# A change to a kernel

A Trainium2 kernel in Tile for eight cores. Each change is traced through the code before it is run; then its result is given, and at the end why.

## The inputs

From the reference program:

~~~python
D_MODEL = 2048
BATCH = 1
SEQ = 256
DEPTH = 1
N_HEADS = 8
HEAD_DIM = 128
N_KV_HEADS = 2
ATTN_WIDTH = N_HEADS * HEAD_DIM
KV_WIDTH = N_KV_HEADS * HEAD_DIM
IDX_HEADS = 16
IDX_DIM = 64
TOPK_MAX = 256
Q_BLOCK = 128
N_BUCKETS = 32
MAX_DISTANCE = 128
POOL_WINDOWS = (2, 4, 8, 16)
N_POOL_GROUPS = 4
POOL_WIDTH = 1024
POOL_GROUP = POOL_WIDTH // N_POOL_GROUPS
PEER_HEADS = 8
PEER_KEYS = 128
PEER_QDIM = 256
PEER_TOPK = 16
N_EXPERTS = PEER_KEYS * PEER_KEYS
PEER_CHUNK = 128
EPS = 1e-6
NEG = -1e30
SPLITS = (ATTN_WIDTH, KV_WIDTH, KV_WIDTH, IDX_HEADS * IDX_DIM, IDX_DIM, IDX_HEADS, POOL_WIDTH, D_MODEL, D_MODEL)
IN_WIDTH = sum(SPLITS)
kernel_name = 'hybrid_dsa_pool_peer_block'
_drawn_inputs = setup_float32
def setup_float32(seed: int = 0) -> dict:
    key = jax.random.key(0)
    ks = jax.random.split(key, 20)
    f32 = jnp.float32
    nrm = lambda k, shape, s: jax.random.normal(k, shape, f32) * s
    return {
        'x': nrm(ks[0], (BATCH, SEQ, D_MODEL), 1.0),
        'c': nrm(ks[1], (BATCH, D_MODEL), 1.0),
        'w_ada': nrm(ks[2], (DEPTH, D_MODEL, 6 * D_MODEL), 0.5 * D_MODEL ** -0.5),
        'b_ada': nrm(ks[3], (DEPTH, 6 * D_MODEL), 0.01),
        'g_norm1': 1.0 + nrm(ks[4], (DEPTH, D_MODEL), 0.05),
        'g_norm2': 1.0 + nrm(ks[5], (DEPTH, D_MODEL), 0.05),
        'w_in': nrm(ks[6], (DEPTH, D_MODEL, IN_WIDTH), D_MODEL ** -0.5),
        'g_q': 1.0 + nrm(ks[7], (DEPTH, HEAD_DIM), 0.05),
        'g_k': 1.0 + nrm(ks[8], (DEPTH, HEAD_DIM), 0.05),
        'rel_bias': nrm(ks[9], (N_BUCKETS, N_HEADS), 0.5),
        'pool_w': nrm(ks[10], (DEPTH, N_POOL_GROUPS, POOL_GROUP, POOL_GROUP), POOL_GROUP ** -0.5),
        'pool_scale': 1.0 + nrm(ks[11], (DEPTH, POOL_WIDTH), 0.05),
        'w_attn_br': nrm(ks[12], (DEPTH, ATTN_WIDTH, D_MODEL), ATTN_WIDTH ** -0.5),
        'w_pool_br': nrm(ks[13], (DEPTH, POOL_WIDTH, D_MODEL), POOL_WIDTH ** -0.5),
        'w_out': nrm(ks[14], (DEPTH, D_MODEL, D_MODEL), D_MODEL ** -0.5),
        'w_peer_q': nrm(ks[15], (DEPTH, D_MODEL, PEER_HEADS * PEER_QDIM), D_MODEL ** -0.5),
        'peer_keys': nrm(ks[16], (DEPTH, PEER_HEADS, 2, PEER_KEYS, PEER_QDIM // 2), (PEER_QDIM // 2) ** -0.5),
        'peer_u': nrm(ks[17], (DEPTH, N_EXPERTS, D_MODEL), D_MODEL ** -0.5),
        'peer_v': nrm(ks[18], (DEPTH, N_EXPERTS, D_MODEL), PEER_HEADS ** -0.5),
    }
def setup_float32(seed=0):
    import zlib
    import numpy as np
    out = dict(_drawn_inputs(seed))
    spreads = {}
    factors = {'b_ada': 5.24,
     'g_norm1': 4.403,
     'g_norm2': 15.885,
     'g_q': 8.0,
     'g_k': 8.0,
     'rel_bias': 3.022,
     'pool_scale': 6.214}
    for name, (base, spread) in spreads.items():
        noise = np.random.default_rng([zlib.crc32(name.encode()), seed]).standard_normal(out[name].shape)
        drawn = base * np.exp(spread * noise) if base else spread * noise
        out[name] = __import__('jax').numpy.asarray(drawn.astype(out[name].dtype))
    for name, factor in factors.items():
        out[name] = (out[name] * factor).astype(out[name].dtype)
    return out
def setup_inputs():
    return {k: jnp.asarray(v).astype(jnp.bfloat16) for k, v in setup_float32(0).items()}
~~~

## The kernel

This version passes the check below. Parts that the changes do not touch are left out, as marked.

~~~python
import math
import ml_dtypes
import numpy as np
import concourse.bass as bass
from concourse import mybir
F32 = mybir.dt.float32
BF16 = mybir.dt.bfloat16
U32 = mybir.dt.uint32
ALU = mybir.AluOpType
ACTF = mybir.ActivationFunctionType
AX = mybir.AxisListType
GROUPS = [list(range(8))]
EPS = 1e-6
ZP = 272
DEPTH = 4
def input_shard_spec():
    c = ("core_a", "core_b", "hbm")
    return {
        "w_attn_br": (None, None, c),
        "w_pool_br": (None, None, c),
        "w_out": (None, None, c),
        "w_peer_q": (None, None, c),
# ... lines 23 to 29 left out
def _bucket(dist):
    n = np.maximum(dist, 0)
    nf = np.maximum(n, 1).astype(np.float32)
    large = 16 + (np.log(nf / np.float32(16)) / math.log(8) * 16).astype(np.int32)
    return np.where(n < 16, n, np.minimum(large, 31))
def _tables():
    k = np.arange(512)
    onehot = (_bucket(255 - k)[None, :] == np.arange(32)[:, None]).astype(ml_dtypes.bfloat16)
    q, s = np.arange(256)[:, None], np.arange(256)[None, :]
    causal = np.where(s <= q, 0.0, -1e30).astype(np.float32)
    band = np.zeros((8, 256, 256), np.float32)
    for r in range(8):
        w = (2, 4, 8, 16)[r // 2]
        for t in range(256):
            st = max(t + 1 - w, 0)
            band[r, st : t + 1, t] = np.float32(1.0) / np.float32(t + 1 - st)
            band[r, t, t] -= 1.0
    eye = np.eye(128, dtype=np.float32)
    sel = np.zeros((128, 2, 96), np.float32)
    for r in range(8):
        for t in range(2):
            sel[r * 16 + np.arange(16), t, 32 + t * 16 + np.arange(16)] = 1.0
    pair = np.eye(16, dtype=np.float32).reshape(16, 8, 2).transpose(1, 0, 2).copy()
    return onehot, causal, band, np.concatenate([eye, eye[::-1]], 1), pair, sel.reshape(128, 192)
def kernel(tc, ins, outs):
    nc = tc.nc
    out = outs[0]
    onehot_np, causal_np, band_np, eye_np, pair_np, sel_np = _tables()
    onehot_d = nc.inline_tensor(onehot_np, name="tb_onehot")
    causal_d = nc.inline_tensor(causal_np, name="tb_causal")
# ... lines 60 to 63 left out
    toep_d = nc.dram_tensor("toep_scratch", [1, 512], BF16)
    pid = nc.sync.partition_id()
    vpid = nc.vector.partition_id()
    apid = nc.scalar.partition_id()
    from contextlib import ExitStack, nullcontext
    with ExitStack() as es:
        P = es.enter_context(tc.tile_pool(name="persist", bufs=1))
        W = es.enter_context(tc.tile_pool(name="work", bufs=2))
        PS = es.enter_context(tc.tile_pool(name="ps", bufs=3, space=bass.MemoryType.PSUM))
        FI = es.enter_context(tc.tile_pool(name="fi", bufs=2, space=bass.MemoryType.PSUM))
        TU = es.enter_context(tc.tile_pool(name="tu", bufs=2, space=bass.MemoryType.PSUM))
        TR = es.enter_context(tc.tile_pool(name="tr", bufs=1, space=bass.MemoryType.PSUM))
        def mmt():
            return PS.tile([128, 512], F32, name="mm", tag="mm")
        def fit():
            return FI.tile([128, 512], F32, name="fi", tag="fi")
        def p(name, shape, dt=F32):
            return P.tile(shape, dt, name=name)
        def f256(name, shape=(128, 256)):
            return W.tile(list(shape), F32, name=name, tag="f256", bufs=7)
        def g256(name, shape=(128, 256)):
            return W.tile(list(shape), F32, name=name, tag="g256", bufs=3)
        R = es.enter_context(tc.tile_pool(name="overlay", bufs=1))
        sizes = {F32: 4, BF16: 2, U32: 4}
        mid = [92672]
        def ov(off, name, shape, dt=F32, bufs=1):
            return R.tile(shape, dt, name=name, offset=off, bufs=bufs)
        def md(name, shape, dt=F32):
            n = int(np.prod(shape[1:])) * sizes[dt]
            t = ov(mid[0], name, shape, dt)
            mid[0] += -(-n // 32) * 32
            assert mid[0] <= 119296, mid[0]
            return t
        def after(d, op):
            tc.add_manual_dep(
                d.ins, op.ins.name,
                mybir.DependencyInfo(mybir.DependencyClass.Sync, mybir.DependencyReason.DATA),
                reason="behind an exchange",
            )
        bulkq = []
        def bulk(out, in_):
            with tc.issue_after(bulkq[-1].ins) if bulkq else nullcontext():
                d = nc.sync.dma_start(out=out, in_=in_)
            if len(bulkq) >= DEPTH:
                tc.add_manual_dep(
                    d.ins, bulkq[-DEPTH].ins.name,
                    mybir.DependencyInfo(mybir.DependencyClass.Sync, mybir.DependencyReason.DATA),
                    reason="bounded load queue",
                )
            bulkq.append(d)
        def bulk_j(dst, src, n=4):
            m = dst.shape[1] // n
            for i in range(n):
                bulk(dst[:, i * m : i * m + m, :], src[:, i * m : i * m + m, :])
        m1_all = p("m1_all", [128, 8, 4])
        EB = 143872
# ... lines 120 to 129 left out
        ) as cc:
            sems = iter(cc.sems)
            def bcast(dst, src, **kw):
                s = next(sems)
                n0 = len(nc.cur_bb.bb.instructions)
                inc = cc.remote_dma_broadcast_einops(dst, src, remote_sem=s, **kw)
                trig = nc.cur_bb.bb.instructions[-1]
                assert len(nc.cur_bb.bb.instructions) > n0
                cc.wait_inc(s, inc, acquire=[dst])
                return trig
# ... lines 140 to 155 left out
            ioti = W.tile([128, 128], mybir.dt.int32, name="ioti", tag="sw")
# ... lines 157 to 160 left out
            def load_ada(m, t):
                bulk_j(t, wada[:, :, bass.ds(pid * 256 + 2048 * m, 256)])
                return t
            def ada_buf(i):
                return ov(76288 + 8192 * (i % 2), f"ada{i}", [128, 16, 256], BF16)
            oh = p("oh", [32, 512], BF16)
            nc.gpsimd.dma_start(out=oh[:], in_=onehot_d[:, :])
            relb = p("relb", [32, 1], BF16)
            with nc.allow_non_contiguous_dma(reason="one column"):
                nc.gpsimd.dma_start(out=relb[:], in_=ins["rel_bias"][:, :])
            prow = p("prow", [128, 128], BF16)
            nc.vector.memset(prow[:], 0.0)
            bada = ins["b_ada"][0].rearrange("(m c) -> m c", m=6)
            for h in range(2):
                nc.sync.dma_start(out=prow[h * 6 : h * 6 + 6, :], in_=bada[:, bass.ds(pid * 256 + 128 * h, 128)])
            nc.gpsimd.dma_start(out=prow[12:28, :], in_=ins["g_norm1"][0].rearrange("(j p) -> j p", p=128))
            nc.gpsimd.dma_start(out=prow[30:31, :], in_=ins["pool_scale"][:, :])
            nc.gpsimd.dma_start(out=prow[31:32, :], in_=ins["g_q"][:, :])
            nc.gpsimd.dma_start(out=prow[32:33, :], in_=ins["g_k"][:, :])
            nc.sync.dma_start(
                out=prow[28:30, :], in_=ins["g_norm2"][0].rearrange("(j p) -> j p", p=128)[bass.ds(pid * 2, 2), :]
            )
            adas = {0: load_ada(0, ada_buf(0)), 1: load_ada(1, ada_buf(1))}
            win = ins["w_in"][0].rearrange("(j p) c -> p j c", p=128)
            wi = ov(16384, "wi", [128, 16, 208], BF16)
            bulk(wi[:, :, 128:208], win[:, :, 2560:2640])
            bulk_j(wi[:, :, 0:128], win[:, :, bass.ds(pid * 128 + 1536, 128)])
            n_m1 = len(bulkq) - 2
            pair = p("pair", [128, 2])
            nc.sync.dma_start(out=pair[64:80, :], in_=pair_d[bass.ds(pid, 1), :, :].rearrange("o p c -> (o p) c"))
            wq = ov(23040, "wq", [128, 16, 256], BF16)
            wv = ov(31232, "wv", [128, 16, 256], BF16)
            bulk_j(wq[:, :, 128:256], win[:, :, bass.ds((pid // 4) * 128 + 1024, 128)])
            bulk_j(wv[:, :, 0:128], win[:, :, bass.ds((pid // 4) * 128 + 1280, 128)])
            bulk_j(wq[:, :, 0:128], win[:, :, bass.ds(pid * 128, 128)])
            bulk_j(wv[:, :, 128:256], win[:, :, bass.ds(pid * 128 + 2640, 128)])
            with tc.issue_after(bulkq[-1].ins):
                pw = p("pw", [128, 2, 128], BF16)
                nc.sync.dma_start(out=pw[:], in_=ins["pool_w"][0, 0].rearrange("(t p) e -> p t e", p=128))
                x_own = md("x_own", [128, 2, 256], BF16)
                nc.sync.dma_start(
                    out=x_own[:], in_=ins["x"][0].rearrange("(t p) d -> p t d", p=128)[:, :, bass.ds(pid * 256, 256)]
                )
                cau = p("cau", [64, 128])
                for hf in range(2):
                    for t in range(2):
                        nc.sync.dma_start(
                            out=cau[hf * 32 + t * 16 : hf * 32 + t * 16 + 16, :],
                            in_=causal_d[bass.ds(pid * 16 + 128 * t, 16), hf * 128 : hf * 128 + 128],
                        )
                sel = p("sel", [128, 2, 96])
                nc.sync.dma_start(out=sel[:], in_=sel_d[:, :].rearrange("p (t q) -> p t q", t=2))
                band = md("band", [128, 2, 256])
                nc.sync.dma_start(out=band[:], in_=band_d[bass.ds(pid, 1), :, :].rearrange("o (t p) c -> p (o t) c", p=128))
            uview = ins["peer_u"][0].rearrange("(b p) d -> p b d", p=128)
            uns = {}
            def load_u(b):
                uns[b] = W.tile([128, 2048], BF16, name="un", tag="un", bufs=4)
                for i in range(2):
                    bulk(uns[b][:, i * 1024 : i * 1024 + 1024], uview[:, b, i * 1024 : i * 1024 + 1024])
            wg = ov(43520, "wg", [128, 16, 512], BF16)
            bulk_j(wg[:, :, 0:256], win[:, :, bass.ds(pid * 256 + 3664, 256)])
            bulk_j(wg[:, :, 256:512], win[:, :, bass.ds(pid * 256 + 5712, 256)])
            wab = ov(119296, "wab", [128, 8, 256], BF16)
            wpb = ov(123392, "wpb", [128, 8, 256], BF16)
# ... lines 226 to 229 left out
            bulk_j(wo, ins["w_out"][0].rearrange("(k p) c -> p k c", p=128))
            n_mk = len(bulkq) - 4
            adas[2] = load_ada(2, ada_buf(2))
            adas[4] = load_ada(4, ov(16384, "ada4", [128, 16, 256], BF16))
            adas[3] = load_ada(3, ov(24576, "ada3", [128, 16, 256], BF16))
            bulk_j(wpq, ins["w_peer_q"][0].rearrange("(k p) c -> p k c", p=128))
            kn = p("kn", [128, 2, 128], BF16)
            bulk(kn, ins["peer_keys"][0, 0].rearrange("t n d -> n t d"))
            for b in range(3):
                load_u(b)
            n_z = len(bulkq) - 6
            cf = p("cf", [128, 16])
            cf_act = nc.scalar.activation(cf[:], c_sb[:], ACTF.Silu)
            warm = p("warm", [128, 1])
            with tc.issue_after(cf_act.ins):
                nc.scalar.activation(warm[:], ones[:, 0:1], ACTF.Sqrt)
            cs = p("cs", [128, 16, 2], BF16)
# ... lines 247 to 250 left out
            def ada_part(ms, ps):
                for m in ms:
                    for h in range(2):
                        o = (h * 6 + m) * 2
                        for j in range(16):
                            lastmm[0] = nc.tensor.matmul(
                                ps[:, o : o + 2], adas[m][:, j, h * 128 : h * 128 + 128], cs[:, j, :],
                                start=(j == 0), stop=(j == 15),
                            )
                lo, n = min(ms), len(ms)
                psv = ps[:, 0:24].rearrange("p (h m u) -> p h m u", h=2, m=6)[:, :, lo : lo + n, :]
                dst = mod[:].rearrange("p (h m) -> p h m", h=2)[:, :, lo : lo + n]
                bb = pt[:, 0:12].rearrange("p (h m) -> p h m", h=2)[:, :, lo : lo + n]
                tmp = W.tile([128, 2, n], F32, name="adat", tag="adat")
                nc.vector.tensor_tensor(tmp[:], bb, psv[:, :, :, 0], ALU.add)
                nc.vector.tensor_add(dst, tmp[:], psv[:, :, :, 1])
            junk = ov(59904, "junk", [128, 2048], BF16)
            ssx = p("ssx", [128, 3])
            junk2 = ov(64000, "junk2", [128, 2048], BF16)
            nc.scalar.activation(junk[:], x_nat[:, 0, :], ACTF.Square, accum_out=ssx[:, 0:1])
            nc.vector.tensor_tensor_reduce(
                junk2[:, 0:1024], x_nat[:, 1, 0:1024], x_nat[:, 1, 0:1024], 1.0, 0.0, ALU.mult, ALU.add,
                accum_out=ssx[:, 1:2],
            )
            nc.scalar.activation(junk2[:, 1024:2048], x_nat[:, 1, 1024:2048], ACTF.Square, accum_out=ssx[:, 2:3])
            nc.vector.tensor_add(ssx[:, 1:2], ssx[:, 1:2], ssx[:, 2:3])
            rst = p("rst", [128, 2])
            nc.vector.tensor_scalar(rst[:], ssx[:, 0:2], 1.0 / 2048, EPS, ALU.mult, ALU.add)
            nc.scalar.activation(rst[:], rst[:], ACTF.Sqrt)
            nc.vector.reciprocal(rst[:], rst[:])
            rbp = mmt()
            for t in range(2):
                dg = W.tile([128, 128], F32, name="dg", tag="dg")
                dg_op = nc.vector.tensor_scalar_mul(dg[:], ident, rst[:, t : t + 1])
                rb_last = nc.tensor.matmul(rbp[:, t * 128 : t * 128 + 128], ones[:], dg[:], start=True, stop=True)
            rb = p("rb", [128, 256])
            rb_act = nc.scalar.copy(rb[:], rbp[:, 0:256])
            pt_ps = TR.tile([128, 128], BF16, name="trp", tag="tr")
            with tc.issue_after(rb_last.ins):
                nc.tensor.transpose(pt_ps[:], prow[:], identb[:])
            pt = p("pt", [128, 33])
            with tc.issue_after(dg_op.ins):
                nc.vector.tensor_copy(pt[:], pt_ps[:, 0:33])
            ps = fit()
            with tc.issue_after(rb_last.ins):
                nc.tensor.matmul(ps[0:1, 0:512], relb[:], oh[:], start=True, stop=True)
            trow = W.tile([1, 512], BF16, name="trow", tag="eq", bufs=1)
            with tc.issue_after(rb_act.ins):
                nc.scalar.copy(trow[:], ps[0:1, 0:512])
            nc.gpsimd.dma_start(out=toep_d[:, :], in_=trow[:])
            def keep_warm(anchor, n):
                ps = fit()
                with tc.issue_after(anchor.ins):
                    for i in range(n):
                        nc.tensor.matmul(ps[:], identb[:], iot8[:, 0:64, :], start=True, stop=True)
            ada_ps = mmt()
            ada_part([0], ada_ps)
# ... lines 308 to 321 left out
            for h in range(2):
                am = W.tile([128, 1], F32, name="am", tag="am")
                am_op = nc.vector.tensor_tensor(am[:], a1ps[h][:, 0:1], pt[:, h * 6 + 1 : h * 6 + 2], ALU.add)
                m1_copy = nc.vector.tensor_tensor(m1[:, 2 * h + 1 : 2 * h + 2], a1ps[h][:, 1:2], am[:], ALU.add)
            after(bulkq[n_m1], am_op)
            m1_trig = bcast(m1_all[:], m1[:], repeat="R p f -> S p R f")
            bias = md("bias", [128, 2, 256], BF16)
# ... lines 329 to 335 left out
            for j0 in range(0, 16, 4):
                tp = TU.tile([128, 4, 256], BF16, name="trx", tag="tu")
# ... lines 338 to 381 left out
            iw_ps = TR.tile([128, 2, 2], F32, name="iwp", tag="tr")
# ... lines 383 to 402 left out
            def emit_u(b, anchor, split=True, act_after=None):
                ut_b = ov(4096 * b, f"uT{b}", [128, 16, 128], BF16)
                for half in range(2):
                    tp = TU.tile([128, 8, 128], BF16, name="tru", tag="tu")
                    with tc.issue_after(anchor.ins):
                        for k in range(8):
                            kk = half * 8 + k
                            last = nc.tensor.transpose(tp[:, k, :], uns[b][:, kk * 128 : kk * 128 + 128], identb[:])
                    dst = ut_b[:, half * 8 : half * 8 + 8, :]
                    if half and split:
                        nc.vector.tensor_copy(dst, tp[:])
                    else:
                        with tc.issue_after(act_after.ins) if act_after else nullcontext():
                            nc.scalar.copy(dst, tp[:])
                uT[b] = ut_b
                return last
            uT = {}
            def colmajor(wt, c0, srcs):
                ps = fit()
                n = len(srcs) * 16
                i = 0
                for j in range(16):
                    for src in srcs:
                        lastmm[0] = nc.tensor.matmul(
                            ps[:, 0:256], wt[:, j, c0 : c0 + 128], src[:, j, :], start=(i == 0), stop=(i == n - 1)
                        )
                        i += 1
                return ps
# ... lines 431 to 457 left out
            for j in range(16):
                kv_last = nc.tensor.matmul(
                    vps[:, 0:64], wv[:, j, 0:128], hq[:, 0, j, :], start=(j == 0), stop=(j == 15)
                )
            v_snd = md("v_snd", [128, 64], BF16)
            nc.scalar.copy(v_snd[:], vps[:, 0:64])
            bcast(v_all[:], v_snd[:], repeat="R p t -> S p R t")
            raw, rn = head_norm(kps, 64, 1, "k", fit())
            k_snd = md("k_snd", [128, 64])
            nc.gpsimd.tensor_tensor(k_snd[:], raw[:], rn[:, 0:64], ALU.mult)
            k_trig = bcast(k_all[:], k_snd[:], repeat="R p t -> S p R t")
            scm = md("scm", [64, 128])
            sc_ps = mmt()
            def select_matmuls(anchor):
                for i in range(4):
                    hf, t = i // 2, i % 2
                    with tc.issue_after(anchor.ins):
                        last = nc.tensor.matmul(
                            sc_ps[0:64, 0:128], sel[:, t, 32 - 32 * hf : 96 - 32 * hf],
                            sc_all[:, t, hf * 128 : hf * 128 + 128], start=(i == 0), stop=(i == 3),
                        )
                return last
            q_ps = fit()
            q_half = None
            for i in range(32):
                src, j = (hh, hl)[i % 2], i // 2
                with tc.issue_after((q_half or kv_last).ins) if i in (0, 16) else nullcontext():
                    q_last = nc.tensor.matmul(
                        q_ps[:, 0:256], wq[:, j, 0:128], src[:, j, :], start=(i == 0), stop=(i == 31)
                    )
                if i == 15:
                    q_half = q_last
                    sel_last = select_matmuls(q_half)
                    q_half = sel_last
            plf = md("plf", [128, 2, 128])
            plf_ps = []
            def pool_part(t):
                ps = fit()
                for j in range(16):
                    last = nc.tensor.matmul(
                        ps[:, 0:128], hh[:, j, t * 128 : t * 128 + 128], wv[:, j, 128:256],
                        start=(j == 0), stop=(j == 15),
                    )
                plf_ps.append(ps)
                return last
            with tc.issue_after(q_last.ins):
                p0_last = pool_part(0)
            kT_ = md("kfull", [128, 4, 64])
            vT_ = md("vfull", [128, 4, 64], BF16)
            kT_copy = nc.scalar.copy(kT_[:], k_all[:, bass.ds(apid // 4 * 4, 4), :])
            with tc.issue_after(kT_copy.ins):
              vT_copy = nc.scalar.copy(vT_[:], v_all[:, bass.ds(apid // 4 * 4, 4), :])
            qraw, qrn = head_norm(q_ps, 256, 0, "q", mmt(), p0_last, vT_copy)
            q_norm = norm_mm[0].ins
            with tc.issue_after(k_trig):
                nc.gpsimd.tensor_tensor(qraw[:], qraw[:], qrn[:], ALU.mult)
            with tc.issue_after(rn_act[0].ins):
                nc.scalar.activation(warm[:], epsc[:], ACTF.Exp)
            xo = md("xo", [128, 2, 256])
            tpx = TU.tile([128, 2, 256], BF16, name="trxo", tag="tu")
            with tc.issue_after(kv_last.ins):
                for h in range(2):
                    for t in range(2):
                        nc.tensor.transpose(
                            tpx[:, h, t * 128 : t * 128 + 128], x_own[:, t, h * 128 : h * 128 + 128], identb[:]
                        )
            nc.scalar.copy(xo[:], tpx[:])
            nc.vector.tensor_tensor(scm[:], sc_ps[0:64, 0:128], cau[:], ALU.add)
            cur = scm
            m8 = p("m8", [64, 8, 8])
            for i in range(8):
                nc.vector.max(m8[:, i, :], cur[:])
                if i < 7:
                    nxt = W.tile([64, 128], F32, name="scw", tag="f256", bufs=7)
# ... lines 532 to 560 left out
            def gate(i, anchor, act_after=None):
                with tc.issue_after(anchor.ins):
                    ps = colmajor(wg, i * 128, (hh,))
                gate_last.append(lastmm[0])
                with tc.issue_after(act_after.ins) if act_after else nullcontext():
                    gate_act[0] = nc.scalar.activation(sg[:, i, :], ps[:, 0:256], ACTF.Tanh, scale=0.5)
            v_sb = md("v_sb", [128, 2, 128], BF16)
            tpv = TR.tile([128, 2, 128], BF16, name="trv", tag="tr")
# ... lines 569 to 582 left out
            for t in range(2):
                ps = lps[t]
                lg = f256("lg")
                mx = W.tile([128, 1], F32, name="mx", tag="mx")
# ... lines 587 to 593 left out
                sm = W.tile([128, 1], F32, name="sm", tag="sm")
# ... lines 595 to 599 left out
            for t in range(2):
                pe, sm = pes[t]
                nc.vector.reciprocal(sm[:], sm[:])
                pb = W.tile([128, 256], BF16, name="pb", tag="pb")
                nc.vector.tensor_scalar_mul(pb[:], pe[:], sm[:])
                tp = TR.tile([128, 2, 128], BF16, name="trp2", tag="tr")
# ... lines 606 to 644 left out
        ) as cc:
# ... lines 646 to 680 left out
            def wo_part(h, dh):
                for k in range(8):
                    last = nc.tensor.matmul(
                        wps[h][:, 0:256], wo[:, k * 2 + dh, h * 128 : h * 128 + 128], mg_all[:, dh, k, :],
                        start=(dh + k == 0), stop=(dh * 8 + k == 15),
                    )
                return last
# ... lines 688 to 692 left out
            with tc.issue_after(mg_add.ins):
                nc.vector.memset(zh[:, :, 256:ZP], 0.0)
                nc.vector.tensor_copy(zh[:, :, 256], modv[:, :, 3])
            wo_last = lastmm[0]
            for h in range(2):
                with tc.issue_after(wo_last.ins):
                    wo_last = wo_part(h, 1)
                ps = wps[h]
                nc.vector.scalar_tensor_tensor(
                    x1[:, h, :], ps[:, 0:256], gth[:, h : h + 1], xo[:, h, :], ALU.mult, ALU.add
                )
                nc.scalar.activation(zh[:, h, 0:256], x1[:, h, :], ACTF.Copy, scale=a2[:, h : h + 1])
                bcast(zh_all[:, h], zh[:, h, :], repeat="R p t -> S p R t")
                sq = f256("sq2")
                sq_act = nc.scalar.activation(sq[:], x1[:, h, :], ACTF.Square)
                sqs.append(sq)
            ss_ps = mmt()
            for h in range(2):
                nc.tensor.matmul(ss_ps[0:1, 0:256], ones[:, 0:1], sqs[h][:], start=(h == 0), stop=(h == 1))
            ss_snd = ov(EB + 9728, "ss_snd", [1, 256])
            after(bulkq[n_z], sq_act)
            nc.vector.tensor_copy(ss_snd[:], ss_ps[0:1, 0:256])
            bcast(ss_all[:], ss_snd[:], repeat="R p t -> S (R p) t")
            pqT = ov(EB + 3072, "pqT", [128, 2, 256])
            with tc.issue_after(sq_act.ins):
                nc.scalar.activation(warm[:], epsc[:], ACTF.Abs_reciprocal_sqrt)
            kT = p("kT", [128, 2, 128])
            tpk = TU.tile([128, 2, 128], BF16, name="trk", tag="tu")
            with tc.issue_after(wo_last.ins):
                for i in range(2):
                    nc.tensor.transpose(tpk[:, i, :], kn[:, i, :], identb[:])
            with tc.issue_after(sq_act.ins):
                nc.scalar.copy(kT[:], tpk[:])
            pps = [mmt(), mmt()]
            def pq_part(h, i):
                for r in range(8):
                    last = nc.tensor.matmul(
                        pps[i][:, 0:257], wpq[:, r * 2 + h, i * 128 : i * 128 + 128], zh_all[:, h, r, 0:257],
                        start=(h + r == 0), stop=(h * 8 + r == 15),
                    )
                return last
            pq_part(0, 0)
            pq_part(0, 1)
            pq_last = pq_part(1, 0)
            r2_ps = fit()
            r2_mm = nc.tensor.matmul(r2_ps[:, 0:256], ones[0:8, :], ss_all[:], start=True, stop=True)
            r2 = ov(EB + 8704, "r2", [128, 256])
            nc.scalar.activation(r2[:], r2_ps[:, 0:256], ACTF.Abs_reciprocal_sqrt, bias=epsc[:], scale=1.0 / 2048)
            with tc.issue_after(r2_mm.ins):
                pq_last = pq_part(1, 1)
            for i in range(2):
                ps = pps[i]
                nc.vector.tensor_tensor(pqT[:, i, :], ps[:, 0:256], r2[:], ALU.mult)
                bc = W.tile([128, 1], F32, name="bc", tag="bc")
                nc.vector.tensor_copy(bc[:], ps[:, 256:257])
                nc.vector.tensor_scalar_add(pqT[:, i, :], pqT[:, i, :], bc[:])
            ls_snd = ov(EB + 7168, "ls_snd", [16, 3, 256], BF16)
            for t in range(2):
                ps = mmt()
# ... lines 752 to 756 left out
                sb = f256("sub", [128, 2, 128])
                nc.scalar.copy(sb[:], ps[:, 0:256].rearrange("p (i n) -> p i n", i=2))
                v16 = W.tile([128, 2, 16], F32, name="v16", tag="v16")
                i16 = W.tile([128, 2, 16], U32, name="i16", tag="i16")
# ... lines 761 to 763 left out
                for i in range(2):
                    s2 = W.tile([128, 128], F32, name="sw", tag="sw")
# ... lines 766 to 779 left out
                b16 = W.tile([128, 16], F32, name="b16", tag="b16")
                p16 = W.tile([128, 16], U32, name="p16", tag="p16")
# ... lines 782 to 787 left out
                ab = W.tile([128, 2, 16], U32, name="ab", tag="ab")
                nc.vector.tensor_scalar(ab[:, 0, :], p16[:], 4, None, ALU.logical_shift_right)
                nc.vector.tensor_scalar(ab[:, 1, :], p16[:], 15, None, ALU.bitwise_and)
                abf = W.tile([128, 2, 16], F32, name="abf", tag="abf")
                nc.vector.tensor_copy(abf[:], ab[:])
                i16f = W.tile([128, 2, 16], F32, name="i16f", tag="i16f")
                nc.vector.tensor_copy(i16f[:], i16[:])
                lst = W.tile([128, 3, 16], BF16, name="lst", tag="lst")
                eq = W.tile([128, 2, 16, 16], F32, name="eq", tag="eq", bufs=1)
# ... lines 797 to 799 left out
                nc.vector.tensor_tensor(
                    eq[:], eq[:], i16f[:].unsqueeze(2).to_broadcast([128, 2, 16, 16]), ALU.mult
                )
                with nc.allow_low_precision(reason="whole numbers below 128"):
                    nc.vector.reduce_sum(lst[:, 0:2, :], eq[:], axis=AX.X)
                nb = W.tile([128, 1], F32, name="nb", tag="nb")
                nc.vector.tensor_scalar_mul(nb[:], b16[:, 0:1], -1.0)
                ge = W.tile([128, 16], F32, name="ge", tag="ge")
                gs = W.tile([128, 1], F32, name="gs", tag="gs")
# ... lines 809 to 811 left out
                tp = TR.tile([16, 3, 128], BF16, name="trl", tag="tr")
                for i in range(3):
                    nc.tensor.transpose(tp[:, i, :], lst[:, i, :], identb[:])
                nc.vector.tensor_copy(ls_snd[:, :, t * 128 : t * 128 + 128], tp[:])
            bcast(ls_all[:], ls_snd[:], rearrange="R k l (S t) -> S (R k) l t")
        g_all = ov(119296, "g_all", [128, 8, 16, 32], BF16)
        pieces = ((0, 0, 256), (1, 0, 128), (1, 128, 128))
        po_red = [
            ov((127488, 131584, 133632)[i], f"po_red{i}", [128, 8, n], BF16) for i, (h, t0, n) in enumerate(pieces)
        ]
        out_all = [
            ov((135680, 139776, 141824)[i], f"out_all{i}", [128, n // 128, 8, 128], BF16)
            for i, (h, t0, n) in enumerate(pieces)
        ]
        with tc.collective(
            replica_groups=GROUPS, sems=7, shared_outs=[g_all[:]] + [t[:] for t in po_red] + [t[:] for t in out_all]
        ) as cc:
            sems = iter(cc.sems)
            g_snd = ov(100864, "g_snd", [128, 8, 16, 32], BF16)
            for t0 in range(0, 32, 8):
                A1 = ov(109056, "A1", [128, 128, 8], BF16, bufs=2)
                A2 = ov(113152, "A2", [128, 128, 8], BF16, bufs=2)
                def lrow(l):
                    return ls_all[:, l, t0 : t0 + 8].unsqueeze(1).to_broadcast([128, 128, 8])
                nc.vector.tensor_tensor(A2[:], iot8[:], lrow(1), ALU.is_equal)
                nc.vector.tensor_tensor(A1[:], iot8[:], lrow(0), ALU.is_equal)
                nc.vector.tensor_tensor(A1[:], A1[:], lrow(2), ALU.mult)
                for u in range(2):
                    ps = fit()
                    for t in range(4):
                        nc.tensor.matmul(
                            ps[:, t * 128 : t * 128 + 128], A2[:, :, u * 4 + t], A1[:, :, u * 4 + t],
                            start=True, stop=True,
                        )
                    nc.scalar.copy(
                        g_snd[:].rearrange("p s i t -> p (s i) t")[:, :, t0 + u * 4 : t0 + u * 4 + 4],
                        ps[:].rearrange("p (t n) -> p n t", t=4),
                    )
            bcast(g_all[:], g_snd[:], rearrange="R p S i t -> S p R i t")
            aT = ov(92672, "aT", [128, 16, 256], BF16)
            for b in range(3, 16):
                load_u(b)
                if b == 8:
                    adas[5] = load_ada(5, ov(82944, "ada5", [128, 16, 256], BF16))
            for b in range(6):
                emit_u(b, pq_last, split=b < 3)
            uT_mm = []
            for b in range(16):
                if b >= 1 and b + 5 < 16:
                    emit_u(b + 5, uT_mm[-1], split=False)
                if b == 8:
                    with tc.issue_after(uT_mm[-1].ins):
                        ada_part([5], fit())
                    uT_mm.append(lastmm[0])
                ps = mmt()
                with tc.issue_after(uT_mm[-1].ins) if uT_mm else nullcontext():
                    for h in range(2):
                        for r in range(8):
# ... lines 870 to 872 left out
                            )
                uT_mm.append(um)
                ub = W.tile([128, 1], F32, name="ub", tag="ub")
                nc.vector.tensor_copy(ub[:], ps[:, 256:257])
                ut = g256("ut")
                nc.vector.tensor_tensor(ut[:], ps[:, 0:256], r2[:], ALU.mult)
                nc.scalar.activation(aT[:, b, :], ut[:], ACTF.Gelu, bias=ub[:])
            vview = ins["peer_v"][0].rearrange("(b p) d -> p b d", p=128)
            vb = {}
            order = (12, 13, 14, 15, 0, 1, 2, 3, 4, 5, 6, 7, 8, 9, 10, 11)
            for b in order:
                off = 4096 * b if b < 12 else 74240 + 4096 * (b - 12)
                vb[b] = ov(off, f"v{b}", [128, 8, 2, 128], BF16)
                bulk(vb[b][:].rearrange("p r h c -> p (r h c)"), vview[:, b, :])
            gt_ps = fit()
            for h in range(2):
                dg = W.tile([128, 128], F32, name="dg2", tag="dg")
                nc.vector.tensor_scalar_mul(dg[:], ident, modv[:, h, 5:6])
                nc.tensor.matmul(gt_ps[:, h * 128 : h * 128 + 128], ones[:], dg[:], start=True, stop=True)
            gtb = ov(118272, "gtb", [128, 256])
            nc.scalar.copy(gtb[:], gt_ps[:, 0:256])
            x1_ps = fit()
            for t in range(2):
                for h in range(2):
                    nc.tensor.transpose(
                        x1_ps[:, t * 256 + h * 128 : t * 256 + h * 128 + 128], x1[:, h, t * 128 : t * 128 + 128], ident
                    )
            x1t = ov(EB + 5120, "x1t", [128, 2, 256])
            nc.scalar.copy(x1t[:], x1_ps[:].rearrange("p (t c) -> p t c", t=2))
            for b in order:
                nc.vector.tensor_mul(
                    aT[:, b, :].rearrange("p (r t) -> p r t", r=8), aT[:, b, :].rearrange("p (r t) -> p r t", r=8),
                    g_all[:, :, b, :],
                )
            held = []
            for i, (h, t0, n) in enumerate(pieces):
                snd = ov((109056, 113152, 115200)[i], f"po_snd{i}", [128, 8, n], BF16)
                for r in range(8):
                    ps = mmt()
                    with tc.issue_after(sum_last.ins) if i and r >= 5 else nullcontext():
                        for q, b in enumerate(order):
                            nc.tensor.matmul(
                                ps[:, 0:n], vb[b][:, r, h, :], aT[:, b, t0 : t0 + n], start=(q == 0), stop=(q == 15)
                            )
                    if r % 2:
                        evac = nc.vector.tensor_copy(snd[:, r, :], ps[:, 0:n])
                    else:
                        nc.scalar.copy(snd[:, r, :], ps[:, 0:n])
                bcast(po_red[i][:], snd[:], rearrange="R p S t -> S p R t")
                nt = n // 128
                o_fin = ov((117248, 117760, 118016)[i], f"o_fin{i}", [128, nt, 128], BF16)
                fps = FI.tile([128, nt, 128], F32, name="fin", tag="fi")
                for t in range(nt):
                    for r in range(8):
                        sum_last = nc.tensor.matmul(
                            fps[:, t, :], po_red[i][:, r, t * 128 : t * 128 + 128], identb[:],
                            start=(r == 0), stop=(r == 7),
                        )
                    tmp = f256("fint", [128, 128])
                    nc.vector.tensor_tensor(tmp[:], fps[:, t, :], gtb[:, h * 128 : h * 128 + 128], ALU.mult)
                    nc.vector.tensor_add(
                        o_fin[:, t, :], tmp[:], x1t[:, t0 // 128 + t, h * 128 : h * 128 + 128]
                    )
                bcast(out_all[i][:], o_fin[:], repeat="R p t c -> S p t R c")
                for d in held:
                    tc.add_manual_dep(
                        d.ins, evac.ins.name,
                        mybir.DependencyInfo(mybir.DependencyClass.Sync, mybir.DependencyReason.DATA),
                        reason="after the last exchange has started",
                    )
                held = []
                for t in range(nt):
                    lo = t0 + t * 128
                    d = nc.sync.dma_start(
                        out=out[0][lo : lo + 128, :].rearrange("p (r h c) -> p r h c", r=8, h=2)[:, :, h, :],
                        in_=out_all[i][:, t, :, :],
                    )
                    if i == 1:
                        held.append(d)
~~~

## The check

Each version is built for the chip and then run in the instruction-level simulator with its race detector on. The run must end, and the outputs must be finite and agree with the reference within bounds. A version can fail by a data race, a semaphore race, a deadlock, NaN or inf, wrong values, a read of memory that it has not written, or a refusal by the build. The simulator fills memory that was never written with NaN and refuses most reads of bytes that still belong to an earlier tile. Tile gives a tile its slot at its first write; tiles of one tag take their slots in the order in which the code first writes them, while other ready work may be reordered; a deadlock over slots is found when the kernel is built.

## Change 1, to the kernel above

~~~diff
--- before.py
+++ after.py
@@ -50,7 +50,7 @@
         for t in range(2):
             sel[r * 16 + np.arange(16), t, 32 + t * 16 + np.arange(16)] = 1.0
     pair = np.eye(16, dtype=np.float32).reshape(16, 8, 2).transpose(1, 0, 2).copy()
-    return onehot, causal, band, np.concatenate([eye, eye[::-1]], 1), pair, sel.reshape(128, 192)
+    return onehot, causal, band.astype(ml_dtypes.bfloat16), np.concatenate([eye, eye[::-1]], 1), pair, sel.reshape(128, 192)
 def kernel(tc, ins, outs):
     nc = tc.nc
     out = outs[0]
@@ -197,10 +197,6 @@
             with tc.issue_after(bulkq[-1].ins):
                 pw = p("pw", [128, 2, 128], BF16)
                 nc.sync.dma_start(out=pw[:], in_=ins["pool_w"][0, 0].rearrange("(t p) e -> p t e", p=128))
-                x_own = md("x_own", [128, 2, 256], BF16)
-                nc.sync.dma_start(
-                    out=x_own[:], in_=ins["x"][0].rearrange("(t p) d -> p t d", p=128)[:, :, bass.ds(pid * 256, 256)]
-                )
                 cau = p("cau", [64, 128])
                 for hf in range(2):
                     for t in range(2):
@@ -210,7 +206,7 @@
                         )
                 sel = p("sel", [128, 2, 96])
                 nc.sync.dma_start(out=sel[:], in_=sel_d[:, :].rearrange("p (t q) -> p t q", t=2))
-                band = md("band", [128, 2, 256])
+                band = md("band", [128, 2, 256], BF16)
                 nc.sync.dma_start(out=band[:], in_=band_d[bass.ds(pid, 1), :, :].rearrange("o (t p) c -> p (o t) c", p=128))
             uview = ins["peer_u"][0].rearrange("(b p) d -> p b d", p=128)
             uns = {}
@@ -237,7 +233,7 @@
             bulk(kn, ins["peer_keys"][0, 0].rearrange("t n d -> n t d"))
             for b in range(3):
                 load_u(b)
-            n_z = len(bulkq) - 6
+            n_z = len(bulkq) - 7
             cf = p("cf", [128, 16])
             cf_act = nc.scalar.activation(cf[:], c_sb[:], ACTF.Silu)
             warm = p("warm", [128, 1])
@@ -291,6 +287,9 @@
             pt = p("pt", [128, 33])
             with tc.issue_after(dg_op.ins):
                 nc.vector.tensor_copy(pt[:], pt_ps[:, 0:33])
+            x_own = md("x_own", [128, 2, 256], BF16)
+            with tc.issue_after(rb_act.ins):
+                nc.scalar.copy(x_own[:], x_nat[:, :, bass.ds(apid * 256, 256)])
             ps = fit()
             with tc.issue_after(rb_last.ins):
                 nc.tensor.matmul(ps[0:1, 0:512], relb[:], oh[:], start=True, stop=True)
@@ -489,7 +488,7 @@
                     q_half = q_last
                     sel_last = select_matmuls(q_half)
                     q_half = sel_last
-            plf = md("plf", [128, 2, 128])
+            plf = md("plf", [128, 2, 128], BF16)
             plf_ps = []
             def pool_part(t):
                 ps = fit()
@@ -723,6 +722,15 @@
                     nc.tensor.transpose(tpk[:, i, :], kn[:, i, :], identb[:])
             with tc.issue_after(sq_act.ins):
                 nc.scalar.copy(kT[:], tpk[:])
+            x1_ps = fit()
+            for t in range(2):
+                for h in range(2):
+                  with tc.issue_after(wo_last.ins):
+                    nc.tensor.transpose(
+                        x1_ps[:, t * 256 + h * 128 : t * 256 + h * 128 + 128], x1[:, h, t * 128 : t * 128 + 128], ident
+                    )
+            x1t = ov(EB + 5120, "x1t", [128, 2, 256])
+            nc.scalar.copy(x1t[:], x1_ps[:].rearrange("p (t c) -> p t c", t=2))
             pps = [mmt(), mmt()]
             def pq_part(h, i):
                 for r in range(8):
@@ -815,16 +823,17 @@
                 nc.vector.tensor_copy(ls_snd[:, :, t * 128 : t * 128 + 128], tp[:])
             bcast(ls_all[:], ls_snd[:], rearrange="R k l (S t) -> S (R k) l t")
         g_all = ov(119296, "g_all", [128, 8, 16, 32], BF16)
-        pieces = ((0, 0, 256), (1, 0, 128), (1, 128, 128))
+        pieces = ((0, 0, 256), (1, 0, 128), (1, 128, 64), (1, 192, 64))
         po_red = [
-            ov((127488, 131584, 133632)[i], f"po_red{i}", [128, 8, n], BF16) for i, (h, t0, n) in enumerate(pieces)
+            ov((127488, 131584, 133632, 134656)[i], f"po_red{i}", [128, 8, n], BF16)
+            for i, (h, t0, n) in enumerate(pieces)
         ]
         out_all = [
-            ov((135680, 139776, 141824)[i], f"out_all{i}", [128, n // 128, 8, 128], BF16)
+            ov((135680, 139776, 141824, 143872)[i], f"out_all{i}", [min(n, 128), -(-n // 128), 8, 128], BF16)
             for i, (h, t0, n) in enumerate(pieces)
         ]
         with tc.collective(
-            replica_groups=GROUPS, sems=7, shared_outs=[g_all[:]] + [t[:] for t in po_red] + [t[:] for t in out_all]
+            replica_groups=GROUPS, sems=9, shared_outs=[g_all[:]] + [t[:] for t in po_red] + [t[:] for t in out_all]
         ) as cc:
             sems = iter(cc.sems)
             g_snd = ov(100864, "g_snd", [128, 8, 16, 32], BF16)
@@ -853,12 +862,12 @@
                 load_u(b)
                 if b == 8:
                     adas[5] = load_ada(5, ov(82944, "ada5", [128, 16, 256], BF16))
-            for b in range(6):
+            for b in range(4):
                 emit_u(b, pq_last, split=b < 3)
             uT_mm = []
             for b in range(16):
-                if b >= 1 and b + 5 < 16:
-                    emit_u(b + 5, uT_mm[-1], split=False)
+                if b >= 1 and b + 3 < 16:
+                    emit_u(b + 3, uT_mm[-1], split=False)
                 if b == 8:
                     with tc.issue_after(uT_mm[-1].ins):
                         ada_part([5], fit())
@@ -891,61 +900,54 @@
                 nc.tensor.matmul(gt_ps[:, h * 128 : h * 128 + 128], ones[:], dg[:], start=True, stop=True)
             gtb = ov(118272, "gtb", [128, 256])
             nc.scalar.copy(gtb[:], gt_ps[:, 0:256])
-            x1_ps = fit()
-            for t in range(2):
-                for h in range(2):
-                    nc.tensor.transpose(
-                        x1_ps[:, t * 256 + h * 128 : t * 256 + h * 128 + 128], x1[:, h, t * 128 : t * 128 + 128], ident
-                    )
-            x1t = ov(EB + 5120, "x1t", [128, 2, 256])
-            nc.scalar.copy(x1t[:], x1_ps[:].rearrange("p (t c) -> p t c", t=2))
             for b in order:
                 nc.vector.tensor_mul(
                     aT[:, b, :].rearrange("p (r t) -> p r t", r=8), aT[:, b, :].rearrange("p (r t) -> p r t", r=8),
                     g_all[:, :, b, :],
                 )
-            held = []
+            last_piece = len(pieces) - 1
             for i, (h, t0, n) in enumerate(pieces):
-                snd = ov((109056, 113152, 115200)[i], f"po_snd{i}", [128, 8, n], BF16)
+                snd = ov((109056, 113152, 115200, 116224)[i], f"po_snd{i}", [128, 8, n], BF16)
                 for r in range(8):
                     ps = mmt()
-                    with tc.issue_after(sum_last.ins) if i and r >= 5 else nullcontext():
+                    with tc.issue_after(sum_last.ins) if i and r >= (5 if i == 1 else 6) else nullcontext():
                         for q, b in enumerate(order):
                             nc.tensor.matmul(
                                 ps[:, 0:n], vb[b][:, r, h, :], aT[:, b, t0 : t0 + n], start=(q == 0), stop=(q == 15)
                             )
                     if r % 2:
-                        evac = nc.vector.tensor_copy(snd[:, r, :], ps[:, 0:n])
+                        nc.vector.tensor_copy(snd[:, r, :], ps[:, 0:n])
                     else:
                         nc.scalar.copy(snd[:, r, :], ps[:, 0:n])
                 bcast(po_red[i][:], snd[:], rearrange="R p S t -> S p R t")
-                nt = n // 128
-                o_fin = ov((117248, 117760, 118016)[i], f"o_fin{i}", [128, nt, 128], BF16)
-                fps = FI.tile([128, nt, 128], F32, name="fin", tag="fi")
-                for t in range(nt):
-                    for r in range(8):
-                        sum_last = nc.tensor.matmul(
-                            fps[:, t, :], po_red[i][:, r, t * 128 : t * 128 + 128], identb[:],
-                            start=(r == 0), stop=(r == 7),
-                        )
+                tok = min(n, 128)
+                o_fin = ov((117248, 117760, 118016, 108032)[i], f"o_fin{i}", [tok, -(-n // 128), 128], BF16)
+                if i < last_piece:
+                    tree = po_red[i]
+                    for m in (4, 2, 1):
+                        nxt = ov(100864 + {4: 0, 2: 4096, 1: 6144}[m], f"sum{m}_{i}", [128, m, n])
+                        nc.vector.tensor_tensor(nxt[:], tree[:, 0:m, :], tree[:, m : 2 * m, :], ALU.add)
+                        tree = nxt
+                for t in range(-(-n // 128)):
+                    fps = FI.tile([tok, 128], F32, name="fin", tag="fi")
+                    if i < last_piece:
+                        sum_last = nc.tensor.transpose(fps[:], tree[:, 0, t * 128 : t * 128 + tok], ident)
+                    else:
+                        for r in range(8):
+                            sum_last = nc.tensor.matmul(
+                                fps[:], po_red[i][:, r, :], identb[:], start=(r == 0), stop=(r == 7)
+                            )
+                    p0 = (t0 + t * 128) % 128
+                    tt = (t0 + t * 128) // 128
                     tmp = f256("fint", [128, 128])
-                    nc.vector.tensor_tensor(tmp[:], fps[:, t, :], gtb[:, h * 128 : h * 128 + 128], ALU.mult)
+                    nc.vector.tensor_tensor(tmp[0:tok, :], fps[:], gtb[0:tok, h * 128 : h * 128 + 128], ALU.mult)
                     nc.vector.tensor_add(
-                        o_fin[:, t, :], tmp[:], x1t[:, t0 // 128 + t, h * 128 : h * 128 + 128]
+                        o_fin[:, t, :], tmp[0:tok, :], x1t[p0 : p0 + tok, tt, h * 128 : h * 128 + 128]
                     )
                 bcast(out_all[i][:], o_fin[:], repeat="R p t c -> S p t R c")
-                for d in held:
-                    tc.add_manual_dep(
-                        d.ins, evac.ins.name,
-                        mybir.DependencyInfo(mybir.DependencyClass.Sync, mybir.DependencyReason.DATA),
-                        reason="after the last exchange has started",
-                    )
-                held = []
-                for t in range(nt):
+                for t in range(-(-n // 128)):
                     lo = t0 + t * 128
-                    d = nc.sync.dma_start(
-                        out=out[0][lo : lo + 128, :].rearrange("p (r h c) -> p r h c", r=8, h=2)[:, :, h, :],
+                    nc.sync.dma_start(
+                        out=out[0][lo : lo + tok, :].rearrange("p (r h c) -> p r h c", r=8, h=2)[:, :, h, :],
                         in_=out_all[i][:, t, :, :],
                     )
-                    if i == 1:
-                        held.append(d)
~~~

### Trace

1. The diff, in order.
 - `_tables` returns `band` as bf16; the SBUF tile `band` becomes BF16 (1024 bytes instead of 2048).
 - The `x_own` DMA is removed; a ScalarE copy from `x_nat` at `apid * 256` replaces it, placed after `pt`.
 - `n_z` moves from -6 to -7 in `bulkq`.
 - `plf` becomes BF16.
 - `x1_ps` (tag `fi`) and `x1t` (EB+5120) move ahead of `pps`.
 - `pieces` grows to four; `po_red`, `out_all`, `po_snd` and `o_fin` get a fourth offset; `sems` goes from 7 to 9.
 - `emit_u` runs four blocks ahead instead of six.
 - Vector add trees `sum{m}_{i}` plus a transpose replace the sum matmuls, except in the last piece; `fps` becomes one tile per `t`.
 - The `held` dependencies go.

2. Do `band` and `plf` still match in dtype? Both were F32 and both are now BF16, so a matmul of one against the other stays uniform. The use itself is left out. Values such as 1/16 - 1 = -0.9375 are exact in bf16, and 1/3 loses under half a percent. The DMA has bf16 on both sides, provided the left-out `band_d` line takes the table's dtype as the printed `inline_tensor` lines do; then no cast occurs on the sync queue.

3. `x_own`: the old load was `ins["x"]` viewed `p t d`, columns `pid * 256`. The new read is `x_nat[:, :, bass.ds(apid * 256, 256)]`. `x_nat` is read earlier as `x_nat[:, 0, :]` into a `[128, 2048]` junk tile and as `x_nat[:, 1, 0:1024]`, so its shape is [128, 2, 2048]; its load is left out. `apid` is the ScalarE id and the copy is on ScalarE. The consumer, the `tpx` transposes, comes much later and reads the same name. `md` space shrinks: 1024 less for `band`, 512 less for `plf`. The anchor `rb_act` is an earlier ScalarE instruction, so no cycle forms.

4. `n_z`: the last seven bulk entries are `kn` and then six halves of `un` 0 to 2. `bulkq[n_z]` is now the `kn` load, and `after(bulkq[n_z], sq_act)` holds it until the second Square. Could that Square need `kn`? It reads `x1[:, 1]`, which comes from `wps[1]`, finished by `wo_part(1, 1)`. `kn` is read only by the `tpk` transposes, issued after `wo_last`, and `kT` feeds scoring later. All of `wpq` precedes `kn` in the queue. No path leads from `kn` back to the Square.

5. Early `x1t`: the transposes read both halves of `x1`, whose Vector writes precede in code, and tracking orders them. `x1_ps` takes one of two `fi` slots and the ScalarE copy frees it; `r2_ps` follows. `x1t` covers EB+5120 to EB+7168, between `pqT` (EB+3072 to EB+5120) and `ls_snd` (EB+7168). The declarations of other EB tiles are partly left out, so an earlier occupant there cannot be checked.

6. Offsets of the last part. `po_red`: 127488+4096=131584, +2048=133632, +1024=134656, +1024=135680, which is where `out_all` starts. `out_all`: 135680+4096=139776, +2048=141824, +2048=143872, +2048=145920, which is EB to EB+2048. The occupant there is not printed. If it is `x1`, its readers now end before the third collective, since the late transposes are gone. `pqT` at EB+3072 is not touched. `po_snd` ends at 116224+1024=117248, where `o_fin` 0 begins.

7. Trees: `sum4_0` is 100864 to 104960, `sum2_0` 104960 to 107008, `sum1_0` 107008 to 108032, and `o_fin3` 108032 to 108288. All lie in the old `g_snd` range, 100864 to 109056, whose broadcast precedes. `aT` ends at 92672+8192=100864. Pieces 1 and 2 reuse the offsets with smaller tiles after the previous readers. `{4: 0, 2: 4096, 1: 6144}` holds the chain of each piece apart. Each add reads `tree[:, 0:m]` and `tree[:, m:2m]`: 8, 4, then 2 rows, all written.

8. Shapes of the finish. Piece 0: t = 0, 1, transpose of [128, 128] into `fps` [128, 128]. Piece 2: `tree[:, 0, 0:64]` gives [64, 128]. Piece 3: `lhsT` [128, 64] against `identb` gives [64, 128]. F32 input, `ident` and output agree in the transposes. `tmp[0:tok, :]` is the only part read. Each `fps` owns a bank and is released by the multiply.

9. Piece 3 has t0 = 192, so `p0` = 64 and `tt` = 1. `nc.vector.tensor_add` then reads `tmp[0:64]` and `x1t[64:128]`, two SBUF inputs in quadrants 0 and 2. Is that legal? The Trainium skill's VectorE page warns that such an instruction can hang with a later Vector instruction, and says the vendor's back end refuses differing start partitions. Tile, for its part, accepts the form and makes the endangered later Vector instructions wait, and this add is not inside `tile_critical`. The hang is closed; a refusal by the vendor's back end stays a real risk. The values are right: tokens 192 to 255 sit on partitions 64 to 127 of `tt` = 1.

10. Semaphores: one for `g_all`, four for `po_red`, four for `out_all`, which is 9. In piece 3, matmuls with r >= 6 go behind piece 2's `sum_last`, which needs `po_red[2]` from every core. Each core sends that before it reaches these matmuls. The blocked Vector adds hold back only later evacuations. No cross-core cycle appears.

11. `emit_u`: blocks 0 to 3 come first; trip 1 emits 4, trip 8 emits 11, trip 12 emits 15. Trip b reads `uT[b]`, emitted at trip b-3. `un` has four slots, and load b+4 waits for emission b, which is always earlier than emission b+4. `ada5` is still consumed at b = 8.

12. `held` only delayed a store. The stores read `out_all` after its broadcast wait and write disjoint rows, 64 each for pieces 2 and 3. No ordering needed for correctness goes with it.

13. Weighing: the riskiest new access is the add with inputs at partitions 0 and 64. Tile's ordering of such Vector instructions closes its hang, with refusal by the build the main remaining risk, then the unseen EB occupants. The forecast is a pass.

Verdict before the run: it passes the check (chance of passing: 66 in 100).

### Result

The version passed the check.

## Why change 1 passed

A near version deadlocked:

~~~text
concourse.bass_interp.DeadlockException: Deadlock detected!
Tile out_all3_1355 (needed by I-1356, InstRemoteDMABroadcastHostgenTriggerAnt from kernel.py::835) is waiting for a slot of tag 'offset=142848 bytes=2048 bufs=1 align_bytes=32' of pool 'overlay' (bufs=1); live tiles on the bytes of that tag's free slots: out_all2_1354.
If tiles on the same bytes must be live at the same time, give one of them other bytes, for example with offset= or a larger ring window.
Core 0, ins I-1427, InstRemoteDMABroadcastHostgenTriggerAnt from kernel.py::135 deadlocked waiting for instruction I-1356, InstRemoteDMABroadcastHostgenTriggerAnt from kernel.py::835 to complete in instruction I-1427
[cut]
~~~

From that version to this one:

~~~diff
--- before.py
+++ after.py
@@ -830,5 +830,5 @@
         ]
         out_all = [
-            ov((135680, 139776, 141824, 142848)[i], f"out_all{i}", [min(n, 128), -(-n // 128), 8, 128], BF16)
+            ov((135680, 139776, 141824, 143872)[i], f"out_all{i}", [min(n, 128), -(-n // 128), 8, 128], BF16)
             for i, (h, t0, n) in enumerate(pieces)
         ]
@@ -922,5 +922,5 @@
                 bcast(po_red[i][:], snd[:], rearrange="R p S t -> S p R t")
                 tok = min(n, 128)
-                o_fin = ov((117248, 117760, 118016, 118144)[i], f"o_fin{i}", [tok, -(-n // 128), 128], BF16)
+                o_fin = ov((117248, 117760, 118016, 108032)[i], f"o_fin{i}", [tok, -(-n // 128), 128], BF16)
                 if i < last_piece:
                     tree = po_red[i]
~~~

The fourth `out_all` tile is where this could most easily have broken. Its shape is `[min(n, 128), -(-n // 128), 8, 128]`. For the pieces with n = 64 that is [64, 1, 8, 128] in BF16, so each partition holds 8 × 128 × 2 = 2048 bytes. Halving the tokens halves the partitions used and leaves the bytes per partition alone. `out_all2` therefore covers 141824 to 143872, and the passing offset 143872 starts `out_all3` exactly at its end.

The near version put `out_all3` at 142848, 1024 bytes further than 141824. The two tiles then shared 142848 to 143872. Its message names this pair: `out_all3_1355` waits for a slot of 2048 bytes at offset 142848, held by live `out_all2_1354`.

Both tiles are listed in `shared_outs`, so they have to be live together. I-1356, likely the opening of the collective, needs both. I-1427, a broadcast, waits for I-1356, and `out_all2` can be released only after later work in that collective. That last link is likely; the message is cut.

The rule, that tiles live together need separate bytes, comes from the message. The near version's deadlock gives no program, so nothing reaches a chip.

The trace in hindsight. The forecast was right. Step 6 decided it: its sum "+2048=143872" for `out_all` 2 is the count that the near version gets wrong.

Step 10 is false in "hold back only later evacuations": the tree adds also precede the same piece's multiply and add on VectorE, whose queue the skill page calls strict FIFO. No cycle follows.

Step 12 is false in "write disjoint rows": piece 0 writes all 256 rows, the same rows that the other pieces write. What keeps its stores apart from theirs is the column index `h`; only pieces 1 to 3 have disjoint rows. The conclusion, that no needed ordering goes with `held`, still holds.

Steps 5 and 6 rested on left-out tiles in the EB region, steps 2 and 3 on the unseen `band_d` and `x_nat` lines; the pass settles these for the check.

Step 9's doubt is settled for the checker only. The VectorE page says the vendor's back end refuses a `tensor_tensor` with SBUF inputs at differing start partitions, which disagrees with the pass only if `tensor_add` lowers to that instruction and the check's build runs that back end; neither is shown. On the chip: not run.

To carry over. When a change splits a buffer with tokens on the partitions, recompute the bytes per partition from the free dimensions before placing the next tile. Check that all tiles listed in one collective's `shared_outs` have separate bytes.
